# A change to a kernel

A Trainium2 kernel in raw Bass. Each change is traced through the code before it is run; then its result is given, and at the end why.

## The inputs

From the reference program:

~~~python
D_MODEL = 1024
BATCH = 1
SEQ = 1024
DEPTH = 1
CONV_WIDTH = D_MODEL // 2
RWKV_WIDTH = D_MODEL - CONV_WIDTH
RWKV_HEAD = 64
RWKV_HEADS = RWKV_WIDTH // RWKV_HEAD
CONV_K = 31
DECAY_LORA = 64
A_LORA = 64
GATE_LORA = 160
D_FF = 2816
FFN_CONV_K = 3
N_RWKV_IN = 3 * RWKV_WIDTH + DECAY_LORA + A_LORA + GATE_LORA
N_IN = 2 * CONV_WIDTH + N_RWKV_IN
RWKV_SPLITS = (RWKV_WIDTH, 2 * RWKV_WIDTH, 3 * RWKV_WIDTH,
               3 * RWKV_WIDTH + DECAY_LORA, 3 * RWKV_WIDTH + DECAY_LORA + A_LORA)
RMS_EPS = 1e-6
LN_EPS = 1e-5
LNX_EPS = 64e-5
DEPTH_2 = 2
HEAD_DIM = 64
ATTN_WIDTH = D_MODEL
N_Q_HEADS = ATTN_WIDTH // HEAD_DIM
N_KV_HEADS = N_Q_HEADS // 4
Q_PER_KV = N_Q_HEADS // N_KV_HEADS
KV_WIDTH = N_KV_HEADS * HEAD_DIM
WINDOW = 128
ATTN_BLOCK = 128
D_INNER = D_MODEL
SSM_HEAD_DIM = 64
N_SSM_HEADS = D_INNER // SSM_HEAD_DIM
N_SSM_GROUPS = 2
SSM_HEADS_PER_GROUP = N_SSM_HEADS // N_SSM_GROUPS
D_STATE = 128
CONV_WIDTH_2 = 4
CHUNK = 128
RMS_EPS_2 = 1e-5
def setup_inputs(seed=0):
    out = dict(first_inputs(seed))
    for name, value in second_inputs(seed + 1).items():
        if name != "x":
            out[name + "_2"] = value
    return out
def setup_inputs(seed=0):
    import zlib
    import numpy as np
    out = dict(_drawn_inputs(seed))
    spreads = {}
    factors = {'mix_post_g': 3.131,
     'conv_dw_b': 6.601,
     'conv_ln_g': 3.947,
     'conv_ln_b': 8.0,
     'w2': 4.409,
     'k_k': 4.347,
     'k_a': 3.777,
     'lnx_g': 5.781,
     'lnx_b': 8.0,
     'ffn_pre_g': 2.762,
     'ffn_post_g': 3.897,
     'ffn_dw_b': 6.919,
     'conv_b_2': 5.768,
     'd_skip_2': 2.752,
     'ssm_norm_w_2': 8.0,
     'sinks_2': 5.386}
    for name, (base, spread) in spreads.items():
        noise = np.random.default_rng([zlib.crc32(name.encode()), seed]).standard_normal(out[name].shape)
        drawn = base * np.exp(spread * noise) if base else spread * noise
        out[name] = __import__('jax').numpy.asarray(drawn.astype(out[name].dtype))
    for name, factor in factors.items():
        out[name] = (out[name] * factor).astype(out[name].dtype)
    return out
~~~

## The kernel

This version passes the check below. Parts that the changes do not touch are left out, as marked.

~~~python
from collections import namedtuple
from contextlib import ExitStack
import numpy as np
import concourse.bass as bass
from concourse import mybir
F32 = mybir.dt.float32
F32R = mybir.dt.float32r
ACT = mybir.ActivationFunctionType
ALU = mybir.AluOpType
AX = mybir.AxisListType.X
P = 128
T = 1024
D = 1024
TT = T // P
KT = D // P
# ... lines 16 to 20 left out
HD = 64
# ... lines 22 to 33 left out
DI = 1024
SH = DI // HD
SG = 2
HG = SH // SG
# ... lines 38 to 44 left out
IN_W = O_DT + SH
ALPHA = (2.0 * LAYERS) ** 0.25
CK2 = 4
COLS = {}
# ... lines 49 to 62 left out
]:
    CONSTS[_name] = (sum(n for _, n in CONSTS.values()), _n)
NCONSTS = sum(n for _, n in CONSTS.values())
def shape_constants():
    i, j = np.arange(P)[:, None], np.arange(P)[None, :]
    r, n = i % CH, np.arange(CH)[None, :]
    block = (r // BLK) == (n // BLK)
    parts = {
        "ident": i == j, "ones": i >= 0 * j, "headsel": (j % 32) == 2 * (j // 32) + i // HD,
        "headpick": np.concatenate([(i % 32) == 2 * q + j // HD for q in range(4)], axis=1),
        "incl_up": r <= n, "diag_up": block & (r < n), "incl_up_2": r <= n, "strict_up": r < n,
        "diag_low": block & (r > n), "off_low": ~block & (r > n), "ident_heads": r == n,
        "chunk_row": np.broadcast_to(np.arange(T) % CH != 0, (P, T)), "tri": i <= j,
        "neg_up": np.where(i > j, -1e30, 0.0), "minus_last": np.where((i == P - 1) & (j >= 0), -1.0, 0.0),
    }
    consts = np.concatenate([np.asarray(parts[n]).astype(np.float32) for n in CONSTS], axis=1)
    q, s = np.arange(P)[:, None], np.arange(2 * P)[None, :]
    dist = q - s + P
    slopes = 2.0 ** (-8.0 * np.arange(1, QH + 1) / QH)
    alibi = np.where((dist >= 0) & (dist < P), -8.0 * slopes[:, None, None] * dist, -1e30)
    return consts, np.ascontiguousarray(alibi.transpose(1, 0, 2).astype(np.float32))
def flat(ap):
    return ap.rearrange("p a b -> p (a b)")
def alloc(m, ctx, name, shape, dtype=F32):
    m.tensors += 1
    return ctx.enter_context(m.nc.sbuf_tensor(f"{name}_sb{m.tensors}", shape, dtype))
def on_the_right(m, ctx, name, shape):
    m.tensors += 1
    return ctx.enter_context(m.nc.sbuf_tensor(f"{name}_sb{m.tensors}", shape, F32, side="right"))
class Machine:
    def __init__(self, nc, t):
        self.nc, self.t = nc, t
        self.ctx = ExitStack()
        self.tensors = 0
        self.phases = 0
        self.used = []
def make(nc, t):
    m = Machine(nc, t)
    sb = lambda name, shape: alloc(m, m.ctx, name, shape)
    m.PS = m.ctx.enter_context(nc.psum_tensor("PS", [P, 8, 512], F32))
    m.cols = sb("cols", [P, NCOLS])
    m.consts = sb("consts", [P, NCONSTS])
# ... lines 105 to 111 stand in the diff
    return m
class Chain:
    def __init__(self, eng, sem):
        self.eng, self.sem, self.n = eng, sem, 0
    def __call__(self, ins):
        self.n += 1
        ins.then_inc(self.sem, 1)
        self.eng.wait_ge(self.sem, self.n)
def phase(m, names):
    m.phases += 1
    handles = [m.nc.alloc_semaphore(f"{n}_{m.phases}") for n in names.split()]
    m.used += handles
    return namedtuple("Signals", names)(*handles)
def recycle(m):
    m.nc.clear_and_free_semaphores(m.used)
    m.used = []
    m.nc.all_engine_barrier()
class AdaRows:
    signals = "k_in0 k_in1 k_in2 k_in3 k_in4 k_in5 k_in6 k_in7 rows rows_out columns biased"
    def __init__(self, m, s, sub, slots, bank, row):
        self.m, self.s, self.sub, self.slots, self.bank, self.row = m, s, sub, slots, bank, row
        self.k_in = [s.k_in0, s.k_in1, s.k_in2, s.k_in3, s.k_in4, s.k_in5, s.k_in6, s.k_in7]
    def load(self, sp, k):
        at = 3 * D * self.sub
        sp.dma_start(self.slots[k], self.m.t.ada_w[k * P:(k + 1) * P, at:at + 2 * D]).then_inc(self.k_in[k], 16)
    def products(self, pe):
        m = self.m
        for k in range(KT):
            pe.wait_ge(self.k_in[k], 16)
            for g in range(4):
                last = pe.matmul(m.PS[32 * g:32 * g + 32, self.bank, :], m.silu_c[:, k:k + 1].to_broadcast([P, 32]),
                                 self.slots[k][:, g * 512:(g + 1) * 512], start=k == 0, stop=k == KT - 1)
        last.then_inc(self.s.rows, 1)
    def move(self, act):
        act.wait_ge(self.s.rows, 1)
        self.m.nc.scalar.copy(self.row, self.m.PS[:, self.bank, :]).then_inc(self.s.rows_out, 1)
    def turn(self, pe):
        pe.wait_ge(self.s.rows_out, 1)
        for c in range(4):
            last = pe.transpose(self.m.PS[:, self.bank, c * P:(c + 1) * P], self.row[:, c * P:(c + 1) * P],
                                self.m.const("ident"))
        last.then_inc(self.s.rows, 1)
    def finish(self, dve):
# ... lines 155 to 159 left out
        m.nc.vector.tensor_tensor(by_group(both), turned, by_group(m.col("ada_b", 2 * KT * i, 2 * KT)), ALU.add
# ... lines 161 to 163 left out
        m.nc.vector.scalar_tensor_tensor(out=m.mod_scale[:, i], in0=both[:, KT:2 * KT], scalar=1.0,
                                         in1=m.col("pre_g", KT * i, KT), op0=ALU.add, op1=ALU.mult
                                         ).then_inc(s.columns, 1)
def bank2(m, b, rows=P):
    return m.PS[0:rows, 2 * b:2 * b + 2, :].rearrange("p a b -> p (a b)")
class NormedIn:
    signals = "in0 in1 in2 in3 in4 in5 in6 in7 sq eps rooted rstd normed turned high free low low_dve"
    ada_signals = " par_in ident_in const_in silu " + AdaRows.signals
    def __init__(self, m, src, norm, HH, HL, X, ev, junk, ada_room):
        self.m, self.src, self.norm, self.HH, self.HL = m, src, norm, HH, HL
        self.X, self.junk, self.ev = X, junk, ev.rearrange("p a (b c) -> p (a b) c", b=2)
        self.s = s = phase(m, self.signals + self.ada_signals)
        self.x_in = [s.in0, s.in1, s.in2, s.in3, s.in4, s.in5, s.in6, s.in7]
        self.ada = AdaRows(m, s, norm, ada_room[:-1], KT - 1, ada_room[-1])
        self.rstd, self.eps = m.small[:, TT:2 * TT], m.small[:, 2 * TT:2 * TT + 1]
        self.sums = m.small[:, 0:TT]
# ... lines 180 to 189 left out
            sp.dma_start(self.X[:, k], self.src[k * P:(k + 1) * P]).then_inc(self.x_in[k], 16)
        for k in range(TT // 2):
            rows(k)
        for k in range(KT):
            if k == KT - 2:
                first_weights(0)
            self.ada.load(sp, k)
        for k in range(TT // 2, TT):
            rows(k)
        first_weights(1)
        sp.dma_start(m.consts[:, P:NCONSTS], m.t.consts[:, P:NCONSTS]).then_inc(s.const_in, 16)
    def bank(self, n):
        return n if n < KT else (1, 3, 4, 5, 6, 7, 4, 5)[n - KT]
    def on_dve(self, n):
        return n % 3 == 0
    def low_done(self, eng, n):
        if self.on_dve(n):
            eng.wait_ge(self.s.low_dve, n // 3 + 1)
        else:
            eng.wait_ge(self.s.low, n - n // 3)
    def ready(self, pe, half, k):
        self.low_done(pe, half * KT + k)
    def turn(self, pe, n):
        m, half, k = self.m, n // KT, n % KT
        if half:
            pe.wait_ge(self.s.normed, TT)
            pe.wait_ge(self.s.free, (self.bank(n) if n < 2 * KT - 2 else n - 4) + 1)
        for j in range(4):
            last = pe.transpose(m.PS[:, self.bank(n), j * P:(j + 1) * P], self.X[:, 4 * half + j, k * P:(k + 1) * P],
                                m.const("ident"))
        last.then_inc(self.s.turned, 1)
    def tensor(self, pe):
        s = self.s
        pe.wait_ge(s.silu, 1)
        pe.wait_ge(s.ident_in, 16)
        pe.wait_ge(s.normed, TT // 2)
        for n in range(KT):
            if n == KT - 1:
                self.ada.products(pe)
                self.ada.turn(pe)
                pe.wait_ge(s.biased, 1)
            self.turn(pe, n)
# ... lines 232 to 238 stand in the diff
            if k:
                act.wait_ge(s.sq, k)
            nc.scalar.activation(self.junk, self.X[:, k], ACT.Square, accum_out=self.sums[:, k:k + 1]).then_inc(s.sq, 1)
            act.wait_ge(s.sq, k + 1)
            nc.scalar.activation(self.rstd[:, k:k + 1], self.sums[:, k:k + 1], ACT.Sqrt, scale=1.0 / D,
                                 bias=self.eps).then_inc(s.rooted, 1)
        for k in range(TT // 2):
            square(k)
        self.ada.move(act)
        act.wait_ge(s.columns, 2)
        for n in range(2 * KT):
            scale, shift = self.scale_shift(n)
            act.wait_ge(s.turned, n + 1)
            nc.scalar.activation(self.HH[self.at(n)], m.PS[:, self.bank(n), :], ACT.Identity, scale=scale, bias=shift
                                 ).then_inc(s.high, 1)
            if TT // 2 <= n + 2 < TT:
                square(n + 2)
    def vector(self, dve):
        m, s, v = self.m, self.s, self.m.nc.vector
        v.memset(self.eps, RMS_EPS).then_inc(s.eps, 1)
        def normalise(k):
            dve.wait_ge(s.rooted, k + 1)
            v.reciprocal(self.rstd[:, k:k + 1], self.rstd[:, k:k + 1]).then_inc(s.rstd, 1)
            dve.wait_ge(s.rstd, k + 1)
            v.tensor_scalar(self.X[:, k], self.X[:, k], self.rstd[:, k:k + 1], None, ALU.mult).then_inc(s.normed, 1)
        for k in range(TT // 2):
            normalise(k)
        self.ada.finish(dve)
        dve.wait_ge(s.columns, 2)
        for n in range(2 * KT):
            scale, shift = self.scale_shift(n)
            dve.wait_ge(s.high, n + 1)
            if n >= 4:
                self.low_done(dve, n - 4)
            v.tensor_scalar(self.ev[:, n % 4], m.PS[:, self.bank(n), :], scale, shift, ALU.mult, ALU.add
                            ).then_inc(s.free, 1)
            if self.on_dve(n):
                dve.wait_ge(s.free, n + 1)
                v.tensor_tensor(self.HL[self.at(n)], self.ev[:, n % 4], self.HH[self.at(n)], ALU.subtract
                                ).then_inc(s.low_dve, 1)
            if TT // 2 <= n + 1 < TT:
                normalise(n + 1)
# ... lines 281 to 298 left out
def in_projection(m, MIX, RKQ, V, LO, WA, G2, HH, HL, h):
    nc, t, PS = m.nc, m.t, m.PS
    with ExitStack() as ctx:
# ... lines 302 to 317 left out
        rows = width
# ... lines 319 to 403 left out
        def _(dve):
            v = nc.vector
            h.vector(dve)
            v.tensor_scalar(om[:], m.col("mu", 0, 15), -1.0, 1.0, ALU.mult, ALU.add).then_inc(s.om, 1)
# ... lines 408 to 410 left out
            def tap():
                q, k = taps.pop(0)
                out, u = MIX[:, q], U[:, q % 2, k:k + T]
                w = m.col("conv_w", q * CONV_K + k)
                if k == 0:
                    ins = v.tensor_scalar(out, u, w, m.col("conv_b", q), ALU.mult, ALU.add)
# ... lines 417 to 420 left out
            for n, (kind, i) in enumerate(jobs):
# ... lines 422 to 430 left out
                elif kind in ("rkv", "lora"):
# ... lines 432 to 435 left out
                    v.scalar_tensor_tensor(out=dst, in0=bank2(m, pair(n), r)[:, 0:T - 1],
                                           scalar=m.col("mu", at)[0:r], in1=dst, op0=ALU.mult, op1=ALU.add
# ... lines 438 to 442 left out
def mixing_operands(m, MIX, RKQ, LO, WA, GM, G2, A, CS, PC, bonus, LB):
# ... lines 444 to 446 left out
    with ExitStack() as ctx:
# ... lines 448 to 466 left out
        rows = lambda g: slice(32 * g, 32 * g + 32)
# ... lines 468 to 494 left out
        def _(pe):
# ... lines 496 to 508 left out
            def ada(j):
# ... lines 510 to 513 left out
                for g in range(4):
                    last = pe.matmul(PS[rows(g), bank, :], m.silu_c[:, k:k + 1].to_broadcast([P, 32]),
# ... lines 516 to 601 left out
        def _(act):
            def square(q):
                if q >= 2:
                    act.wait_ge(s.ss, q - 1)
                nc.scalar.activation(SQ[:, q % 2], K(q), ACT.Square, scale=m.col("k_k", q)).then_inc(s.sq, 1)
            def decay_and_rate(q):
                act.wait_ge(s.z, q + 1)
                nc.scalar.activation(CS[:, q], pair(0), ACT.Sigmoid, bias=m.col("w0", q)).then_inc(s.sig, 1)
                nc.scalar.activation(A[:, q], pair(1), ACT.Sigmoid, bias=m.col("a0", q)).then_inc(s.sig, 1)
# ... lines 611 to 658 left out
        def _(dve):
            v = nc.vector
            def first(q):
# ... lines 662 to 665 left out
                v.tensor_scalar(EX[:, q % 2, 0], A[:, q], m.col("k_a", q), om[:, q:q + 1], ALU.mult, ALU.add
# ... lines 667 to 694 left out
            for q in range(CT):
                v.tensor_scalar(Q(q), K(q), m.col("k_k", q), None, ALU.mult).then_inc(s.kq, 1)
            v.tensor_scalar(om[:], m.col("k_a", 0, CT), -1.0, 1.0, ALU.mult, ALU.add).then_inc(s.sel, 1)
            v.tensor_tensor(rk_sel[:], m.const("headsel").rearrange("p (q c) -> p q c", c=32),
                            m.col("r_k", 0, CT).unsqueeze(2).to_broadcast([P, CT, 32]), ALU.mult).then_inc(s.sel, 1)
# ... lines 700 to 718 left out
            v.tensor_tensor(by_group(both), turned, by_group(m.col("ada_b", 2 * KT, 2 * KT)), ALU.add
# ... lines 720 to 723 left out
            v.scalar_tensor_tensor(out=m.mod_scale[:, 1], in0=both[:, KT:2 * KT], scalar=1.0,
                                   in1=m.col("pre_g", KT, KT), op0=ALU.add, op1=ALU.mult)
# ... lines 726 to 734 left out
def rwkv_recurrence(m, RKQ, V, A, PC, LO, G2, bonus, MIX, LB, turned_rows, rows_ahead):
    nc, t, PS = m.nc, m.t, m.PS
    with ExitStack() as ctx:
# ... lines 738 to 745 left out
        S = alloc(m, ctx, "state", [P, 3, CT, HD])
# ... lines 747 to 755 left out
        LNX = LO[:, 0].rearrange("p (a c) -> p a c", a=2)
# ... lines 757 to 796 left out
        plan = [step for _, step in sorted(plan, key=lambda step: round(step[0], 3))]
        count, filled, emptied, before, last_in, done = {"act": 0, "dve": 0}, {}, {}, {}, {}, 0
# ... lines 799 to 824 left out
        def _(sp):
# ... lines 826 to 828 left out
            for i, row in enumerate((P2[:, 0], P4[:, 0])):
                sp.dma_start(row, t.w_out[(i + CT) * P:(i + CT + 1) * P]).then_inc(rows_ahead[i], 16)
# ... lines 831 to 1179 left out
class LastRows:
    def __init__(self, m, Y, Y2, GT, VB, LNX, st, out):
        self.m, self.Y, self.Y2, self.GT, self.VB, self.LNX, self.st, self.out = m, Y, Y2, GT, VB, LNX, st, out
# ... lines 1183 to 1201 left out
        rows = lambda i: self.LNX[:, i].rearrange("p (q c) -> p q c", q=CT)
# ... lines 1203 to 1222 left out
def out_projection(m, tiles, w, GM, X, dst, h, up, U, late, ahead, rows_ahead, values):
    nc, t, PS = m.nc, m.t, m.PS
    with ExitStack() as ctx:
# ... lines 1226 to 1229 left out
        tmp = alloc(m, ctx, "scaled", [P, 2, D])
# ... lines 1231 to 1318 left out
        def _(act):
            def part(n):
# ... lines 1321 to 1323 left out
                if q >= CT and not g:
                    i = q - CT
                    nc.scalar.activation(tiles[q], tiles[q], ACT.Silu, scale=m.col("conv_ln_g", i),
                                         bias=m.col("conv_ln_b", i)).then_inc(s.gate, 1)
# ... lines 1328 to 1371 left out
        def _(dve):
# ... lines 1373 to 1395 left out
            def gain(k):
# ... lines 1397 to 1399 left out
                v.scalar_tensor_tensor(out=tmp[:, k % 2], in0=bank2(m, k % G), scalar=rstd[:, k:k + 1],
                                       in1=GM, op0=ALU.mult, op1=ALU.mult).then_inc(s.ps_free, 1)
                dve.wait_ge(s.ps_free, k + 1)
                v.tensor_tensor(X[:, k], X[:, k], tmp[:, k % 2], ALU.add).then_inc(s.done, 1)
# ... lines 1404 to 1418 left out
class MidNorm:
    signals = ("squared rooted inverse normed turned high free "
               "low_dve low_pool")
    def __init__(self, m, X):
        self.m, self.X = m, X
        self.s = s = phase(m, self.signals)
        self.kept = [m.nc.alloc_semaphore(f"mid_row_{k}") for k in range(TT)]
        self.sums, self.rstd = m.small[:, 6 * TT:7 * TT], m.small[:, 7 * TT:8 * TT]
        self.eps = m.small[:, 2 * TT:2 * TT + 1]
# ... lines 1428 to 1482 left out
UP_SIGNALS = "raw0 raw1 raw_free ready high split tile_done ps_free tap2 chain silu mid"
def up_projection(m, MID, HH, HL, h, up, RAW, U, WH, WL, first_raw, first_loaded, first_split):
    nc, t, PS = m.nc, m.t, m.PS
    with ExitStack() as ctx:
# ... lines 1487 to 1493 left out
        col = lambda name, at: m.cols[:, bass.ds(at + COLS[name][0], 1)]
        def mixed_high(act, i, j):
            act.wait_ge(s.mid, i * 2 + j + 1)
            for c in range(2):
                ch = i * 2 + (j + c * FT)
                act.wait_ge(s.tile_done, i * 4 + 2 * j + c + 1 + 2)
                nc.scalar.activation(Z[:, c], bank2(m, 2 * j + c), ACT.Identity,
                                     scale=col("ffn_w", i * 6 + (j + c * FT) * 3 + 2), bias=col("ffn_b", ch)
                                     ).then_inc(s.tap2, 1)
            act.wait_ge(s.ps_free, i * 4 + 2 * j + 1 + 4)
            nc.scalar.activation(Z[:, 0], Z[:, 0], ACT.Silu).then_inc(s.silu, 1)
        def mixed(dve, i, j):
            v = nc.vector
            for c in range(2):
                n = 2 * j + c
                dve.wait_ge(s.tap2, i * 4 + n + 1)
                for tap in (1, 2):
                    z = Z[:, c, tap:T]
                    ins = v.scalar_tensor_tensor(out=z, in0=bank2(m, n)[:, 0:T - tap],
                                                 scalar=col("ffn_w", i * 6 + (j + c * FT) * 3 + 2 - tap),
# ... lines 1514 to 1518 left out
            dve.wait_ge(s.silu, i * 2 + j + 1)
# ... lines 1520 to 1625 left out
def down_projection(m, MID, GM, src, dst, ahead, dst_stored, W0, RAW, raw_in, split, up, mixed_high, mixed):
    nc, t, PS = m.nc, m.t, m.PS
    SLOTS, FIRST, LAST = 5, 3, 5
    with ExitStack() as ctx:
# ... lines 1630 to 1639 left out
        X = MID[:, 0:TT]
# ... lines 1641 to 1774 left out
class Ahead:
    def __init__(self, m, raw, layer, w, at):
        self.raw = raw
        self.src = w[:, at:at + P].rearrange("(k p) n -> p k n", p=P)
        self.ahead_in = m.nc.alloc_semaphore(f"ahead_in_{layer}")
    def load(self, sp):
        sp.dma_start(self.raw, self.src).then_inc(self.ahead_in, 16)
class Landing:
    def __init__(self, m, XB, AA, YS):
        self.XB, self.AA, self.YS = XB, AA, YS
        self.pieces = YS[:].rearrange("p a (b n) -> p (a b) n", n=NH)
        s = phase(m, "xb_in0 xb_in1 aa_in0 aa_in1 first_in0 first_in1 first_in2 first_in3 half_stored rest_stored")
        self.xb_in, self.aa_in = [s.xb_in0, s.xb_in1], [s.aa_in0, s.aa_in1]
        self.first_in = [s.first_in0, s.first_in1, s.first_in2, s.first_in3]
        self.half_stored, self.rest_stored = s.half_stored, s.rest_stored
# ... lines 1790 to 1795 left out
        last = pe.transpose(m.PS[:, bank, j * P:(j + 1) * P], X[:, 4 * half + j, k * P:(k + 1) * P], m.const("ident"))
    return last
class TurnedIn:
    def __init__(self, m, HH, HL, banks, ahead, last_row=None):
        self.m, self.HH, self.HL, self.banks, self.ahead = m, HH, HL, banks, ahead
        self.last_row = last_row
        self.s = phase(m, "turned high low inverse shifted row")
    def at(self, n):
        return slice(None), n % KT, slice(n // KT * NH, (n // KT + 1) * NH)
    def tensor(self, pe, half):
        m, s = self.m, self.s
        if half and self.last_row:
            pe.wait_ge(s.row, 1)
        for n in range(max(half * KT, self.ahead), half * KT + KT):
            held = [i for i in range(n) if self.banks[i] == self.banks[n]]
            if held:
                pe.wait_ge(s.low, held[-1] + 1)
            turn_rows(m, pe, m.HT, self.banks[n], n).then_inc(s.turned, 1)
    def ready(self, pe, half, k):
        pe.wait_ge(self.s.low, half * KT + k + 1)
    def high_ready(self, pe, half, k):
        pe.wait_ge(self.s.high, half * KT + k + 1)
    def scalar(self, act):
        for n in range(2 * KT):
            if n >= self.ahead:
                act.wait_ge(self.s.turned, n - self.ahead + 1)
            self.m.nc.scalar.copy(self.HH[self.at(n)], self.m.PS[:, self.banks[n], :]).then_inc(self.s.high, 1)
    def sync(self, sp):
        if self.last_row:
            sp.wait_ge(self.s.row, 1)
            sp.dma_start(self.last_row.dst, self.last_row.x).then_inc(self.last_row.stored, 16)
    def vector(self, dve):
        s, v, row = self.s, self.m.nc.vector, self.last_row
        for n in range(2 * KT):
            dve.wait_ge(s.high, n + 1)
            v.tensor_tensor(self.HL[self.at(n)], self.m.PS[:, self.banks[n], :], self.HH[self.at(n)],
                            ALU.subtract).then_inc(s.low, 1)
            if n == 0 and row:
                v.reciprocal(row.rstd, row.rstd).then_inc(s.inverse, 1)
                v.scalar_tensor_tensor(out=row.x, in0=row.x, scalar=row.minus_mean, in1=row.gain,
                                       op0=ALU.add, op1=ALU.mult).then_inc(s.shifted, 1)
                dve.wait_ge(s.inverse, 1)
                dve.wait_ge(s.shifted, 1)
                v.scalar_tensor_tensor(out=row.x, in0=row.x, scalar=row.rstd, in1=row.offset,
                                       op0=ALU.mult, op1=ALU.add).then_inc(s.row, 1)
class LastRow:
    def __init__(self, m, YS, dst, stored):
        self.x, self.dst, self.stored = m.HT[:, TT - 1], dst[(TT - 1) * P:TT * P], stored
# ... lines 1844 to 1856 stand in the diff
    def scalar_raw(self, act):
        s, nc = self.s, self.m.nc
        act.wait_ge(s.par_in, 32)
        nc.scalar.activation(self.rows[:, 1], self.rows[:, 1], ACT.Exp).then_inc(s.e, 1)
        act.wait_ge(s.ab, 1)
        nc.scalar.activation(self.tmp[:, 0], self.DT[:], ACT.Abs).then_inc(s.e, 1)
        act.wait_ge(s.e, 2)
        nc.scalar.activation(self.tmp[:, 1], self.tmp[:, 0], ACT.Exp, scale=-1.0).then_inc(s.e, 1)
    def scalar_sums(self, act):
        s, nc = self.s, self.m.nc
        act.wait_ge(s.sums, 1)
        nc.scalar.activation(self.EI[:], self.sums, ACT.Exp).then_inc(s.ex, 1)
        nc.scalar.mul(self.NA[:], self.sums, -1.0).then_inc(s.acs, 1)
    def scalar_ends(self, act):
        s, nc = self.s, self.m.nc
        act.wait_ge(s.last, 1)
        nc.scalar.activation(self.CD[:], self.ends, ACT.Exp).then_inc(s.ex, 1)
        act.wait_ge(s.ex, 3)
        nc.scalar.activation(self.DE[:], self.DE[:], ACT.Exp)
        act.wait_ge(s.turned, 1)
        nc.scalar.copy(self.tmp[:, 0], self.m.PS[:, 3, 0:TT * SH]).then_inc(s.ex, 1)
        act.wait_ge(s.ex, 4)
        act.dma_start(self.rows_d, self.tmp[:, 0]).then_inc(s.row_out, 16)
    def vector(self, dve):
        s, v = self.s, self.m.nc.vector
        do = Chain(dve, s.chain)
        ax, e, sv, z, poly = (self.tmp[:, i] for i in range(5))
        by_head = lambda ap: ap.rearrange("p (c h) -> p c h", h=SH)
        every = lambda row: row.unsqueeze(1).to_broadcast([P, TT, SH])
        dve.wait_ge(s.par_in, 32)
        v.tensor_tensor(by_head(self.DT[:]), by_head(self.DT[:]), every(self.rows[:, 0]), ALU.add).then_inc(s.ab, 1)
        dve.wait_ge(s.e, 3)
        do(v.tensor_scalar(sv, e, 2.0, None, ALU.add))
        do(v.reciprocal(sv, sv))
        do(v.tensor_tensor(sv, sv, e, ALU.mult))
        do(v.tensor_tensor(z, sv, sv, ALU.mult))
        do(v.tensor_scalar(poly, z, 2.0 / 17, 2.0 / 15, ALU.mult, ALU.add))
        for n in range(13, 0, -2):
            do(v.tensor_tensor(poly, poly, z, ALU.mult))
            do(v.tensor_scalar(poly, poly, 2.0 / n, None, ALU.add))
        do(v.tensor_tensor(poly, poly, sv, ALU.mult))
        do(v.scalar_tensor_tensor(out=self.DT[:], in0=self.DT[:], scalar=0.0, in1=poly, op0=ALU.max, op1=ALU.add))
        do(v.scalar_tensor_tensor(out=by_head(self.DA[:]), in0=by_head(self.DT[:]), scalar=-1.0,
                                  in1=every(self.rows[:, 1]), op0=ALU.mult, op1=ALU.mult))
        dve.wait_ge(s.acs, 1)
        dve.wait_ge(s.last, 1)
        dve.wait_ge(s.ex, 2)
        v.tensor_tensor(self.DE[:], self.ends, self.NA[:], ALU.add).then_inc(s.ex, 1)
    def tensor_sums(self, pe):
        pe.wait_ge(self.s.chain, 5 + 2 * 7 + 3)
        pe.matmul(self.sums, self.m.const("tri"), self.DA[:], start=True, stop=True).then_inc(self.s.sums, 1)
    def tensor_ends(self, pe):
        pe.wait_ge(self.s.acs, 1)
        pe.matmul(self.ends, self.m.const("minus_last"), self.NA[:], start=True, stop=True).then_inc(self.s.last, 1)
        pe.transpose(self.m.PS[:, 3, 0:TT * SH], self.NA[:], self.m.const("ident")).then_inc(self.s.turned, 1)
def projections_and_attention(m, layer, w, sinks, HH, HL, x, step, attn_d, xbc_d, gate_d, primed, land, w_out, src_stored):
    nc, t, PS = m.nc, m.t, m.PS
    G4 = 4
    with ExitStack() as ctx:
        KH = land.YS
        V = alloc(m, ctx, "v", [P, TT, KVW])
# ... lines 1918 to 1923 stand in the diff
        PT = alloc(m, ctx, "probs_turned", [P, 2, 2, G4 * P])
        SK = alloc(m, ctx, "sinks", [P, QH])
        MX, NM, DN, ES, RD = (alloc(m, ctx, n, [P, 2, G4]) for n in (
            "maxima", "minus_max", "sums", "sink_terms", "inverse_sums"))
        QT = m.HT[:, 0:4]
        AT = m.HT[:, 4:8]
        s = phase(m, "raw0 raw1 raw2 split wchain tile act_free dve_free tap silu stage0 stage1 bias0 bias1 sink_in "
                     "swapped scored biased neg exps rden chain probs turned moved0 moved1 outed gated "
                     "stored small small_free")
        raw_in, stage, bias_in = [s.raw0, s.raw1, s.raw2], [s.stage0, s.stage1], [s.bias0, s.bias1]
        block = ctx.enter_context(nc.Block())
        units = [(g, nb) for g in range(KVH) for nb in range(TT)]
        N = len(units)
        lo = lambda nb: P if nb == 0 else 0
        first = [("k", 0), ("k", 1), ("v", 0), ("v", 1), ("dt", 0), ("q", 0), ("q", 1), ("za", 0), ("za", 1)]
        rest = [("xbc", i) for i in range(XT)] + [("zs", i) for i in range(KT)]
        beside = []
        for g in range(KVH):
            ahead = [] if g == KVH - 1 else [("q", 2 * g + 2), ("q", 2 * g + 3), ("za", 2 * g + 2), ("za", 2 * g + 3)]
            beside += ahead + rest[:TT - len(ahead)]
            rest = rest[TT - len(ahead):]
        jobs = first + beside
        F = len(first)
        where = {job: n for n, job in enumerate(jobs)}
        column = {"q": O_Q, "k": O_K, "v": O_V, "za": O_ZA, "zs": O_ZS, "xbc": O_XBC, "dt": IN_W - P}
        staged = [job for job in jobs if job[0] in ("v", "dt", "xbc", "zs")]
        slot = {job: j % 2 for j, job in enumerate(staged)}
        before = {job: sum(o[0] in ("xbc", "zs") for o in staged[:j] if slot[o] == slot[job])
                  for j, job in enumerate(staged)}
        dve_jobs = [job for job in jobs if job[0] == "xbc"]
        act_jobs = [job for job in jobs if job[0] != "xbc"]
        def free(eng, n):
            if jobs[n][0] == "xbc":
                eng.wait_ge(s.dve_free, dve_jobs.index(jobs[n]) + 1)
            else:
                eng.wait_ge(s.act_free, act_jobs.index(jobs[n]) + 1)
        pair = lambda n: 2 + n % 2
        @block.sync
        def _(sp):
            x.sync(sp)
            step.sync(sp)
            sp.dma_start(SK[:], sinks.to_broadcast([P, QH])).then_inc(s.sink_in, 16)
            for n, (kind, i) in enumerate(jobs):
# ... lines 1967 to 2003 left out
        def _(pe):
# ... lines 2005 to 2029 left out
            def scores(u):
# ... lines 2031 to 2033 left out
                if u == 1:
                    pe.wait_ge(step.s.ex, 4)
# ... lines 2036 to 2067 left out
            for n, job in enumerate(first):
# ... lines 2069 to 2089 left out
                if job == ("za", 0):
                    pe.wait_ge(s.small_free, 2)
                    step.tensor_sums(pe)
            step.tensor_ends(pe)
# ... lines 2094 to 2130 left out
        def _(act):
# ... lines 2132 to 2147 left out
            def evacuate(n):
# ... lines 2149 to 2166 left out
                elif kind == "za":
# ... lines 2168 to 2170 left out
                    nc.scalar.activation(AT[:, i % 4], src, ACT.Silu).then_inc(s.act_free, 1)
                elif kind in ("v", "dt"):
                    nc.scalar.copy(st, src).then_inc(s.act_free, 1)
                elif kind == "zs":
                    nc.scalar.activation(st, src, ACT.Silu).then_inc(s.act_free, 1)
                    act.wait_ge(s.act_free, act_jobs.index((kind, i)) + 1)
                    store((kind, i))
                else:
                    ch = layer * XT + i
                    nc.scalar.activation(st, src, ACT.Identity, bias=m.col("conv_b_2", ch),
                                         scale=m.col("conv_w_2", ch * CK2 + CK2 - 1)).then_inc(s.tap, 1)
            def finish(n):
                job = jobs[n]
                if job[0] == "xbc":
                    act.wait_ge(s.dve_free, dve_jobs.index(job) + 1)
                    nc.scalar.activation(ST[:, slot[job]], ST[:, slot[job]], ACT.Silu).then_inc(s.silu, 1)
                    silus[0] += 1
                    act.wait_ge(s.silu, silus[0])
# ... lines 2189 to 2206 left out
            for n in range(F - 1):
# ... lines 2208 to 2212 left out
                if jobs[n] == ("q", 0):
                    act.wait_ge(s.small, 2)
                    nc.scalar.copy(step.DT[:].rearrange("p (l h) -> p l h", l=TT), PS[:, 0:2, :].rearrange(
                        "p a (b c) -> p (a b) c", b=4)[:, :, P - SH:P]).then_inc(s.small_free, 1)
                    step.scalar_raw(act)
                if jobs[n] == ("za", 0):
                    step.scalar_sums(act)
            step.scalar_ends(act)
# ... lines 2221 to 2234 left out
            act.wait_ge(step.s.row_out, 16)
        @block.vector
        def _(dve):
# ... lines 2238 to 2265 left out
            def taps(n):
# ... lines 2267 to 2271 left out
                for tap in range(1, CK2):
                    ins = v.scalar_tensor_tensor(out=st[:, tap:T], in0=bank2(m, pair(n))[:, 0:T - tap],
                                                 scalar=m.col("conv_w_2", ch * CK2 + CK2 - 1 - tap),
# ... lines 2275 to 2288 left out
            step.vector(dve)
# ... lines 2290 to 2302 left out
def state_space_and_mix(m, layer, d_skip, xbc_d, gate_d, rows_d, attn_d, y_d, src, w, ln_g, ln_b, dst, ahead,
                        DT, A, NA, EI, DE, CD, land, gates_stored, src_stored, dst_stored):
# ... lines 2305 to 2309 left out
    with ExitStack() as ctx:
# ... lines 2311 to 2314 left out
        E = alloc(m, ctx, "decays", [P, SLOTS, SH, P])
# ... lines 2316 to 2320 left out
        skip = alloc(m, ctx, "skip_rows", [P, 2, SH])
# ... lines 2322 to 2327 left out
        Y, S = YS[:, 0:2], YS[:, 2:4]
# ... lines 2329 to 2339 left out
        by_head = lambda ap: ap.rearrange("p (h c) -> p h c", h=SH)
        wide = lambda ap, c: ap[:, c * SH:(c + 1) * SH].unsqueeze(2).to_broadcast([P, SH, HD])
# ... lines 2342 to 2345 left out
        before = lambda u: u - 1 if u < FREE else u - 3
# ... lines 2347 to 2361 left out
        def _(sp):
            def rows(c):
                sp.dma_start(E[:, c % SLOTS], rows_d[c * SH:(c + 1) * SH].unsqueeze(0).to_broadcast([P, SH, P])
                             ).then_inc(row_in[c % SLOTS], 16)
            def rate_rows(c):
                if c >= 2:
                    sp.wait_ge(s.yo_out, c - 1)
                pairs = rows_d[c * SH:(c + 1) * SH].rearrange("(q a) t -> a q t", a=2)
# ... lines 2370 to 2380 left out
            def piece_of(i):
                part, q = i // KT, i % KT
                row, half = part // 2 * KT + q, part % 2
                return w[row * P:(row + 1) * P, half * NH:(half + 1) * NH]
# ... lines 2385 to 2394 left out
            sp.dma_start(skip, d_skip.to_broadcast([P, SH])).then_inc(s.skip_in, 16)
# ... lines 2396 to 2445 left out
        def _(pe):
# ... lines 2447 to 2485 left out
            def from_state(c):
                pe.wait_ge(s.st_out, c)
                pe.wait_ge(s.y, c)
                for h in range(SH):
# ... lines 2490 to 2499 left out
            def within(c):
# ... lines 2501 to 2503 left out
                for h in range(SH):
# ... lines 2505 to 2565 left out
        def _(pool):
# ... lines 2567 to 2575 left out
            def grow(c):
# ... lines 2577 to 2579 left out
                nc.gpsimd.tensor_tensor(by_head(S[:, (c + 1) % 2]), by_head(S[:, c % 2]), wide(CD, c), ALU.mult
# ... lines 2581 to 2604 left out
        def _(act):
# ... lines 2606 to 2646 left out
            def floors(c):
                e = E[:, c % SLOTS]
                act.wait_ge(row_in[c % SLOTS], 16 * (c // SLOTS + 1))
                for h in range(SH):
                    at = c * SH + h
                    nc.scalar.activation(e[:, h], e[:, h], ACT.Relu, bias=A[:, at:at + 1]).then_inc(s.floored, 1)
            def exps(c):
                e = E[:, c % SLOTS]
                act.wait_ge(s.floored, SH * (c + 1))
# ... lines 2656 to 2720 left out
        def _(dve):
# ... lines 2722 to 2762 left out
            def weigh(c):
                dve.wait_ge(s.exps, c + 1)
                dve.wait_ge(s.cb, c + 1)
                for g in range(SG):
                    e = E[:, c % SLOTS, 8 * g:8 * g + 8]
                    cb = BC[:, c % 2, (2 + g) * P:(3 + g) * P].unsqueeze(1).to_broadcast([P, SH // SG, P])
                    v.tensor_tensor(e, e, cb, ALU.mult).then_inc(s.masked, 1)
            def inputs(c):
# ... lines 2771 to 2774 left out
                v.tensor_tensor(by_head(XDT[:]), heads(X_ST), wide(DT, c), ALU.mult).then_inc(s.xdt, 1)
                v.tensor_tensor(by_head(XDE[:]), heads(X_ST), wide(DE, c), ALU.mult).then_inc(s.xde, 1)
# ... lines 2777 to 2785 left out
            def normalise(c):
                dve.wait_ge(s.spread, c + 1)
                for q in range(KT):
                    h = YT[:, c % 2, q]
                    ins = v.scalar_tensor_tensor(out=h, in0=h, scalar=m.col("norm_w_2", layer * KT + q),
# ... lines 2791 to 2793 left out
            v.tensor_scalar(A[:], NA[:], -1.0, None, ALU.mult).then_inc(s.kept, 1)
            v.tensor_tensor(DE[:], DE[:], DT[:], ALU.mult).then_inc(s.kept, 1)
# ... lines 2796 to 2875 left out
def first_block(m, gate, x_mid, dst, ahead, dst_stored):
    nc, t = m.nc, m.t
    with ExitStack() as whole:
        GM = [gate, on_the_right(m, whole, "gate", [P, D])[:]]
        with ExitStack() as mixing:
            MIX = alloc(m, mixing, "mix", [P, CT, T])
            V = alloc(m, mixing, "values", [P, CT, T])
            with ExitStack() as operands:
                WA = on_the_right(m, operands, "lora_w", [P, CW])
                G2 = on_the_right(m, operands, "g2", [P, 2, CW])
                LO = alloc(m, operands, "lora", [P, 3, T])
                RKQ = alloc(m, operands, "rkq", [P, 3 * CT, T])
                with ExitStack() as parts:
                    HH = alloc(m, parts, "h_high", [P, KT, T], F32R)
                    with ExitStack() as early:
                        ADA = alloc(m, early, "ada_rows", [P, KT, T])
                    HL = alloc(m, parts, "h_low", [P, KT, T], F32R)
# ... lines 2893 to 2898 left out
                    LB = alloc(m, inner, "ln_wide", [P, T])
                    PC = alloc(m, inner, "chunk_decay", [P, CT, T // CH])
                    bonus = alloc(m, inner, "bonus", [P, TT * RH])
                    mixing_operands(m, MIX, RKQ, LO, WA, GM, G2, m.HT[:, 0:CT], m.HT[:, CT:2 * CT], PC,
                                    bonus, LB)
                    rows_ahead = [nc.alloc_semaphore(f"out_weights_{i}") for i in range(2)]
                    late, ahead_rows = rwkv_recurrence(m, RKQ, V, m.HT[:, 0:CT], PC, LO, G2, bonus, MIX, LB, WA,
                                                       rows_ahead)
        recycle(m)
        with ExitStack() as mixed:
            tiles = [V[:, q] for q in range(CT)] + [MIX[:, q] for q in range(CT)]
            up = phase(m, UP_SIGNALS)
            U = alloc(m, mixed, "up_first", [P, 2, 2, KT, P], F32R)
            alloc(m, mixed, "values_till_read", [P, CT, T])
            X = alloc(m, mixed, "x_tokens", [P, TT, D])
            h = MidNorm(m, X)
            RAW = out_projection(m, tiles, t.w_out, GM[0], X, x_mid, h, up, U, late, ahead_rows,
                                 rows_ahead, V)
        with ExitStack() as ctx:
            MID = alloc(m, ctx, "mid", [P, FT, T])
            parts_0 = [alloc(m, ctx, n, [P, 2, KT, P], F32R) for n in ("up_high", "up_low")]
            with ExitStack() as parts:
                HH, HL = (alloc(m, parts, n, [P, KT, T], F32R) for n in ("h_high", "h_low"))
                first = phase(m, "raw0 raw1 split")
                first_loaded = [first.raw0, first.raw1]
                first_raw = gate.rearrange("p (a n) -> p a n", a=2)
                last_mixed = up_projection(m, MID, HH, HL, h, up, RAW, U, *parts_0,
                              first_raw,
                              first_loaded, first.split)
            down_projection(m, MID, GM[1], x_mid, dst, ahead, dst_stored, parts_0, first_raw, first_loaded, first.split,
                            up, *last_mixed)
def second_layer(m, i, src, dst, primed, after, src_stored, dst_stored, kept):
    t = m.t
    row = lambda ap: ap[i:i + 1]
    scratch = lambda name, tiles: m.nc.dram_tensor(f"{name}_{i}", (TT, P, tiles, P), F32, kind="Internal").ap()
    attn_d, xbc_d, gate_d = scratch("attn", KT), scratch("xbc", XT), scratch("gate", KT)
    y_d = scratch("state_out", KT)
    rows_d = m.nc.dram_tensor(f"running_sums_{i}", (TT * SH, P), F32, kind="Internal").ap()
    with ExitStack() as whole:
        DT, DA, NA, EI, DE, CD, XB, AA, YS = kept
        with ExitStack() as ctx:
            HH, HL = (alloc(m, ctx, n, [P, KT, T], F32R) for n in ("x_high", "x_low"))
# ... lines 2941 to 2947 stand in the diff
                            row(t.ln_b_2), dst, after, DT, DA, NA, EI, DE, CD, land, gates_stored, src_stored, dst_stored)
def hybrid_kernel(nc, t):
    m = make(nc, t)
    between = lambda name: nc.dram_tensor(name, (T, D), F32, kind="Internal").ap()
    x_mid, x1, x2 = between("after_mixing"), between("after_first_block"), between("after_first_layer")
    shared = on_the_right(m, m.ctx, "gate_or_weights", [P, D])[:]
    weights = [Ahead(m, shared.rearrange("p (k n) -> p k n", k=KT), i, t.w_in_2[i], O_K) for i in range(LAYERS)]
    rows_stored = [nc.alloc_semaphore(f"rows_stored_{i}") for i in range(LAYERS)]
    first_block(m, shared, x_mid, x1, weights[0], rows_stored[0])
    m.HT = alloc(m, m.ctx, "HT_2", [P, KT, T])
    recycle(m)
    kept = [alloc(m, m.ctx, n, [P, TT * SH]) for n in ("dt", "dta", "na", "ei", "de", "cd")]
    kept += [alloc(m, m.ctx, "xbc", [P, 2, XT, P]), alloc(m, m.ctx, "attn_raw", [P, 2, KT, P]),
             alloc(m, m.ctx, "y_and_state", [P, 4, DI])]
    second_layer(m, 0, x1, x2, weights[0], weights[1], rows_stored[0], rows_stored[1], kept)
    recycle(m)
    second_layer(m, 1, x2, t.out, weights[1], None, rows_stored[1], None, kept)
    m.ctx.close()
def laid_out(inputs):
    import numpy as _np
    a = {k: _np.ascontiguousarray(v) for k, v in inputs.items()}
    column = lambda v: v.reshape(-1, P).T
    taps = lambda w: _np.transpose(w.reshape(w.shape[0], -1, P), (2, 1, 0)).reshape(P, -1)
    mu = _np.zeros((15 * P,), a["rwkv_mu"].dtype)
    mu[:a["rwkv_mu"].shape[1]] = a["rwkv_mu"][0]
    ada = a["ada_b"][0].reshape(6, D)
    parts = {
        "c": column(a["c"][0]), "ada_b": _np.concatenate([column(ada[i]) for i in (0, 1, 3, 4)], axis=1),
        "pre_g": _np.concatenate([column(a["mix_pre_g"][0]), column(a["ffn_pre_g"][0])], axis=1),
        "mu": column(mu), "conv_b": column(a["conv_dw_b"][0]), "conv_ln_g": column(a["conv_ln_g"][0]),
        "conv_ln_b": column(a["conv_ln_b"][0]), "w0": column(a["w0"][0]), "a0": column(a["a0"][0]),
        "k_k": column(a["k_k"][0]), "k_a": column(a["k_a"][0]), "r_k": column(a["r_k"][0].reshape(-1)),
        "conv_w": taps(a["conv_dw_w"][0]), "ffn_b": column(a["ffn_dw_b"][0]), "ffn_w": taps(a["ffn_dw_w"][0]),
        "conv_b_2": _np.concatenate([column(a["conv_b_2"][i]) for i in range(LAYERS)], axis=1),
        "norm_w_2": _np.concatenate([column(a["ssm_norm_w_2"][i]) for i in range(LAYERS)], axis=1),
        "conv_w_2": _np.concatenate([taps(a["conv_w_2"][i]) for i in range(LAYERS)], axis=1),
    }
    consts, alibi = shape_constants()
    arrays = {
        "cols": _np.ascontiguousarray(_np.concatenate([parts[n] for n in COLS], axis=1)),
        "consts": consts, "alibi": alibi, "x": a["x"][0],
    }
    for name in ("ada_w", "w_in", "w_out", "w_up", "w_down", "w2", "a2", "g2"):
# ... lines 2991 to 2995 left out
    for name in ("dt_bias_2", "a_log_2", "d_skip_2", "sinks_2", "ln_g_2", "ln_b_2"):
        arrays[name] = a[name]
    return {k: _np.ascontiguousarray(v) for k, v in arrays.items()}
def kernel(**inputs):
# ... lines 3000 to 3005 left out
    tensors = {
        n: nc.dram_tensor(n, a.shape, _mybir.dt.from_np(a.dtype), kind="ExternalInput").ap()
# ... lines 3008 to 3014 left out
~~~

## The check

Each version is built for the chip and then run in the instruction-level simulator with its race detector on. The run must end, and the outputs must be finite and agree with the reference within bounds. A version can fail by a data race, a semaphore race, a deadlock, NaN or inf, wrong values, a read of memory that it has not written, or a refusal by the build. The simulator fills memory that was never written with NaN and refuses most reads of bytes that still belong to an earlier tile. The race detector takes semaphore waits and drains, with what follows from them, as order. Queue order serves between TensorE's matmuls and transposes, except in the row-tile case below; on another engine it does not order a compute instruction's write after an earlier compute instruction's read, whatever the distance. It also counts as data races, when nothing orders them, two engines on one PSUM bank and 32-partition quadrant, reads included; two matmuls from different row tiles of one tiling mode into one bank and quadrant; and two Pool instructions in which different Q7 cores both read or both write the same 16 partitions, the cores being counted from each operand's start partition. A wait on an engine's compute instruction covers its earlier compute instructions. Most reads of SBUF or PSUM bytes last written under another tensor's name are refused, padding included.

## Change 1, to the kernel above

~~~diff
--- before.py
+++ after.py
@@ -105,7 +105,7 @@
     m.mod_shift = sb("mod_shift", [P, 2, KT])
     m.mod_scale = sb("mod_scale", [P, 2, KT])
     m.small = sb("small", [P, 64])
-    m.silu_c = sb("silu_c", [P, KT])
+    m.silu_c = sb("silu_c", [P, 4 * KT])[:, 0:KT]
     m.HT = None
     m.col = lambda name, k=0, n=1: m.cols[:, COLS[name][0] + k:COLS[name][0] + k + n]
     m.const = lambda name: m.consts[:, CONSTS[name][0]:CONSTS[name][0] + CONSTS[name][1]]
@@ -232,7 +232,7 @@
     def scalar(self, act):
         m, s, nc = self.m, self.s, self.m.nc
         act.wait_ge(s.par_in, 16)
-        nc.scalar.activation(m.silu_c[:], m.col("c", 0, KT), ACT.Silu).then_inc(s.silu, 1)
+        nc.scalar.activation(m.silu_c, m.col("c", 0, KT), ACT.Silu).then_inc(s.silu, 1)
         act.wait_ge(s.eps, 1)
         def square(k):
             act.wait_ge(self.x_in[k], 16)
@@ -1844,13 +1844,14 @@
         self.minus_mean, self.rstd = (m.small[:, (i + 1) * TT - 1:(i + 1) * TT] for i in (2, 3))
         self.gain, self.offset = YS[:, 2], YS[:, 3]
 class StepSizes:
-    def __init__(self, m, ctx, dt_bias, a_log, DT, NA, EI, DE, CD, DA, rows_d):
+    def __init__(self, m, dt_bias, a_log, DT, NA, EI, DE, CD, DA, rows_d):
         self.m, self.dt_bias, self.a_log, self.rows_d = m, dt_bias, a_log, rows_d
         self.DT, self.NA, self.EI, self.DE, self.CD, self.DA = DT, NA, EI, DE, CD, DA
-        self.rows = alloc(m, ctx, "dt_rows", [P, 2, SH])
-        self.tmp = alloc(m, ctx, "dt_tmp", [P, 5, TT * SH])
         self.s = phase(m, "par_in ab e chain sums acs last ex turned row_out")
         self.sums, self.ends = m.PS[:, 0, 0:TT * SH], m.PS[:, 2, 0:TT * SH]
+    def place(self, ctx):
+        self.rows = alloc(self.m, ctx, "dt_rows", [P, 2, SH])
+        self.tmp = alloc(self.m, ctx, "dt_tmp", [P, 5, TT * SH])
     def sync(self, sp):
         sp.dma_start(self.rows[:, 0], self.dt_bias.to_broadcast([P, SH])).then_inc(self.s.par_in, 16)
         sp.dma_start(self.rows[:, 1], self.a_log.to_broadcast([P, SH])).then_inc(self.s.par_in, 16)
@@ -1918,6 +1919,7 @@
         RAW = land.XB[:].rearrange("p a k n -> p (a k n)").rearrange("p (s k n) -> p s k n", s=3, k=KT)
         WH = alloc(m, ctx, "w_high", [P, 2, KT, P], F32R)
         WL = alloc(m, ctx, "w_low", [P, 2, KT, P], F32R)
+        step.place(ctx)
         ST = alloc(m, ctx, "staged", [P, 2, T])
         BIAS = land.AA[:].rearrange("p a (g b) n -> p a g (b n)", g=G4)
         SC = alloc(m, ctx, "scores", [P, 2, G4, 2 * P])
@@ -2941,7 +2943,7 @@
             land = Landing(m, XB, AA, YS)
             x = (TurnedIn(m, HH, HL, AFTER_LAYER, KT, LastRow(m, YS, src, src_stored)) if i else
                  TurnedIn(m, HH, HL, AFTER_DOWN, AHEAD_IN_DOWN))
-            step = StepSizes(m, ctx, row(t.dt_bias_2), row(t.a_log_2), DT, NA, EI, DE, CD, DA, rows_d)
+            step = StepSizes(m, row(t.dt_bias_2), row(t.a_log_2), DT, NA, EI, DE, CD, DA, rows_d)
             gates_stored = projections_and_attention(m, i, t.w_in_2[i], row(t.sinks_2), HH, HL, x, step, attn_d, xbc_d,
                                                      gate_d, primed, land, t.w_out_2[i], src_stored)
         state_space_and_mix(m, i, row(t.d_skip_2), xbc_d, gate_d, rows_d, attn_d, y_d, src, t.w_out_2[i], row(t.ln_g_2),
~~~

### Trace

1. The hunks, in order.
   - `make`: `m.silu_c` becomes the first KT = 8 columns of a [P, 32] F32 tensor. The row goes from 32 to 128 bytes, and the name now holds an access pattern instead of a tensor.
   - `NormedIn.scalar`: the SiLU output is written `m.silu_c` instead of `m.silu_c[:]`.
   - `StepSizes.__init__`: loses `ctx` and the two allocations; a new `place(ctx)` makes `dt_rows` [P, 2, 16] (128 bytes) and `dt_tmp` [P, 5, 128] (2560 bytes).
   - `projections_and_attention`: calls `step.place(ctx)` after `WL` and before `ST`.
   - `second_layer`: drops `ctx` from the constructor call.
   No semaphore, PSUM bank or wait is altered.

2. Is `m.silu_c` legal where it is used? The writer is `nc.scalar.activation(m.silu_c, m.col("c", 0, KT), ACT.Silu)`. Its output is [128, 8], as is the input `m.cols[:, 0+...:8+...]`, so the shapes match. The readers printed are `m.silu_c[:, k:k + 1].to_broadcast([P, 32])` in `AdaRows.products` and in the `ada` of `mixing_operands`. Slicing an access pattern a second time is what `self.rstd[:, k:k + 1]` does on `m.small[:, TT:2 * TT]`, and broadcasting one is what `m.col("r_k", 0, CT).unsqueeze(2).to_broadcast(...)` does. For k = 0, 3 and 7 the columns read are 0, 3 and 7, all inside the 8 written.

3. Does the wider row break the partition rule? The Trainium skill's SBUF page says that dim 0 must step exactly one row of the tensor. The row is now 32 elements, and a slice of columns 0 to 8 keeps the step of 32 with a count of 8 along the partition. The stationary operand is one column repeated 32 times by a zero step along the free dim, and the start 4k bytes is a multiple of 4. Columns 8 to 31 are never written, but no printed line reads them. `pe.wait_ge(s.silu, 1)` precedes the first product, so order is as it was.

4. Space, first for the second-layer stage, which can be added up.
   - Common tensors: the columns in `laid_out` sum to 8+32+16+15+4·8+124+44+132+24+16+96 = 539, or 2156 bytes. The constants, with CH taken as 64, come to 3·128+512+7·64+1024+3·128 = 2752, or 11008 bytes. The modulation tensors are 128, `small` 256, `silu_c` now 128.
   - The sum of these is 13676 bytes.
   - `HT_2` 32768, six kept rows 3072, `xbc` 12288, `attn_raw` 8192, `y_and_state` 16384: 72704.
   - `HH` and `HL` 65536; `V` 8192; `WH` and `WL` 16384; `dt_rows` and `dt_tmp` 2688; `ST`, `SC`, `PT` 24576; `SK` 64; five small ones 160: 117600.
   - Right side, `gate_or_weights`: 4096.
   - The total is 13676 + 72704 + 117600 + 4096 = 208076 bytes, against about 208 KiB = 212992 usable. About 4.9 KB is left, more than alignment of a few small tensors takes.
   The move itself adds nothing. For the other stages the growth is 96 bytes; their totals rest partly on left-out allocations and cannot be formed.

5. Are `self.rows` and `self.tmp` defined before use? `__init__` now only calls `phase` and takes the PSUM views, and neither needs them. Uses are in `sync`, `scalar_raw`, `scalar_ends` and `vector`, called inside the block; `block = ctx.enter_context(nc.Block())` comes after `step.place(ctx)`. The constructor call passes row(dt_bias), row(a_log), DT, NA, EI, DE, CD, DA, rows_d: nine values for the nine parameters after `m`. The build meets no missing attribute or argument.

6. Lifetime: could the new `ctx` free the tensors while still in use? The context belongs to `projections_and_attention`, and the block is entered later, so it exits first. The last access of `dt_tmp` is `act.dma_start(self.rows_d, self.tmp[:, 0]).then_inc(s.row_out, 16)`, and the ACT stream has `act.wait_ge(step.s.row_out, 16)` as its last line in the block. The store has therefore read its source before the space is handed on. `state_space_and_mix` takes `rows_d` and the kept tensors, not `step`.

7. What moved in memory? Counted from the end of `HL`, earlier: `dt_rows` at 0, `dt_tmp` at 128, `V` at 2688, `WH` at 10880, `WL` at 19072, `ST` at 27264. Now: `V` at 0, `WH` at 8192, `WL` at 16384, `dt_rows` at 24576, `dt_tmp` at 24704, `ST` at 27264. `ST`, `SC`, `PT` and the rest stand where they did relative to `HL`. That matters because `gates_stored` is handed on to the next function, which suggests stores out of `ST` that may still be running; their source overlaps the same later tensors as before.

8. Could an old access race with the first writes at the moved addresses? An early one is `step.sync`: two loads into `dt_rows` with no wait of their own, in a place formerly part of `WL`. In layer 0 the preceding stage is the first block, closed by `recycle(m)` with `all_engine_barrier()`. What may still run includes the row stores of `down_projection` (`rows_stored[0]`). Their rows are `X = MID[:, 0:TT]`, the lowest 32 KiB after the common tensors, exactly where `HT_2` lies. The offset of `dt_rows` there is 72704 + 65536 + 24576 = 162816, far above it.

9. In layer 1 the preceding stage is `state_space_and_mix` of layer 0, again followed by `recycle(m)`. The row left to layer 1 is `m.HT[:, TT - 1]`, which `LastRow` finishes and stores from `HT_2`; that region is disjoint from `V`, `WH`, `WL` and the moved rows. Whether any other store runs past that block's end lies in left-out lines. The prefetch `Ahead.load` goes into `gate_or_weights` on the right, which did not move.

10. Are the moved tensors written under their own names before they are read? `dt_rows`: both halves are loaded, and both ACT and DVE have `wait_ge(s.par_in, 32)`, the full count of two loads. `dt_tmp`: slot 0 gets Abs, slot 1 Exp after `act.wait_ge(s.e, 2)`; DVE waits for `s.e` at 3, then writes `sv`, `z` and `poly` before reading them, each through `Chain`. The chain count stays 5 + 2·7 + 3 = 22, as in `tensor_sums`.

11. The uniform shift by 96 bytes after `silu_c`: does it separate tensors that share bytes by design, such as `MID` and `HT_2`? Both are placed after the same common tensors on the left, so both move together, and right-side tensors keep their places. Offsets stay multiples of 4, which is all the element-alignment rule requires.

12. Weighing: no fault has turned up. The riskiest new access is the load into the relocated `dt_rows`, closed against the compute of earlier stages by `m.nc.all_engine_barrier()` in `recycle`, against the row stores of steps 8 and 9 by its place, and against its readers by `wait_ge(s.par_in, 32)`. What remains is space in stages not fully printed, with growth of 96 bytes. The forecast is that the version passes.

Verdict before the run: it passes the check (chance of passing: 95 in 100).

### Result

The version passed the check. It also gave the right result on a Trainium2 chip.

## Why change 1 passed

A near version failed with a data race:

~~~text
RaceCondition: Single-core race (core 0)
WRITE(w_high_sb104) without proper synchronization with prior op READ(staged_sb83) that updates stage0_14 to 160, but this WRITE only waited on stage0_14 >= 144 since its last clear or decrement (32 increments before that are not counted). The prior op is SDMA packets on HWDGE queue of Activation (qActDynamicHW) engines 0,1,2,3,4,5,6,7,8,9,10,11,12,13,14,15 (#28 on engine 0).
[cut]
~~~

From that version to this one:

~~~diff
--- before.py
+++ after.py
@@ -1845,11 +1845,12 @@
         self.gain, self.offset = YS[:, 2], YS[:, 3]
 class StepSizes:
-    def __init__(self, m, ctx, dt_bias, a_log, DT, NA, EI, DE, CD, DA, rows_d):
+    def __init__(self, m, dt_bias, a_log, DT, NA, EI, DE, CD, DA, rows_d):
         self.m, self.dt_bias, self.a_log, self.rows_d = m, dt_bias, a_log, rows_d
         self.DT, self.NA, self.EI, self.DE, self.CD, self.DA = DT, NA, EI, DE, CD, DA
-        self.rows = on_the_right(m, ctx, "dt_rows", [P, 2, SH])
-        self.tmp = on_the_right(m, ctx, "dt_tmp", [P, 5, TT * SH])
         self.s = phase(m, "par_in ab e chain sums acs last ex turned row_out")
         self.sums, self.ends = m.PS[:, 0, 0:TT * SH], m.PS[:, 2, 0:TT * SH]
+    def place(self, ctx):
+        self.rows = alloc(self.m, ctx, "dt_rows", [P, 2, SH])
+        self.tmp = alloc(self.m, ctx, "dt_tmp", [P, 5, TT * SH])
     def sync(self, sp):
         sp.dma_start(self.rows[:, 0], self.dt_bias.to_broadcast([P, SH])).then_inc(self.s.par_in, 16)
@@ -1919,4 +1920,5 @@
         WH = alloc(m, ctx, "w_high", [P, 2, KT, P], F32R)
         WL = alloc(m, ctx, "w_low", [P, 2, KT, P], F32R)
+        step.place(ctx)
         ST = alloc(m, ctx, "staged", [P, 2, T])
         BIAS = land.AA[:].rearrange("p a (g b) n -> p a g (b n)", g=G4)
@@ -2942,5 +2944,5 @@
             x = (TurnedIn(m, HH, HL, AFTER_LAYER, KT, LastRow(m, YS, src, src_stored)) if i else
                  TurnedIn(m, HH, HL, AFTER_DOWN, AHEAD_IN_DOWN))
-            step = StepSizes(m, ctx, row(t.dt_bias_2), row(t.a_log_2), DT, NA, EI, DE, CD, DA, rows_d)
+            step = StepSizes(m, row(t.dt_bias_2), row(t.a_log_2), DT, NA, EI, DE, CD, DA, rows_d)
             gates_stored = projections_and_attention(m, i, t.w_in_2[i], row(t.sinks_2), HH, HL, x, step, attn_d, xbc_d,
                                                      gate_d, primed, land, t.w_out_2[i], src_stored)
~~~

The easiest thing to break was the place of `ST` ("staged"). Its last stores can outlive the block: `state_space_and_mix` receives `gates_stored`. By the printed allocations the order after `HL` was 2688 bytes of `dt_rows` and `dt_tmp`, then `V`, `WH`, `WL` (8192 each), so `ST` began at 27264. `step.place(ctx)` stands between `WL` and `ST`, so `ST` still begins at 24576 + 2688 = 27264.

The near version put both tensors `on_the_right`, so `ST` slid to 24576. Its message names a write of `w_high_sb104` against the read of `staged_sb83` that raises `stage0_14` to 160. There are 20 xbc and zs stores (12 + 8). Slot 0 takes ten of them, the last being ("zs", 7), so 160 is that final store, and the writer had waited only for 144.

That `w_high` is likely a tensor of `state_space_and_mix`; its allocation and waits are left out. The deciding rule, from the message, is that a write over bytes a DMA still reads must be ordered after that DMA, as by a wait for its full count. This version leaves the old overlap alone.

The `silu_c` view keeps a one-row partition step, the rule of the Trainium skill's SBUF page.

The trace in hindsight. The forecast was right. Step 7 decided it: `ST` stays at 27264 while V, WH and WL move down 2688, and stores from `ST` may outlive the block. Recounted: 539 columns, 2752 constants, 13676 + 72704 + 117600 + 4096 = 208076 bytes, leaving about 4,800; chain 22. Step 12 names the `dt_rows` load as riskiest; the near run points instead at `ST`. Steps 7, 8 and 9 lean on left-out lines for which stores outlive a stage, and step 4 leaves some space totals unformed. The pass settles space in every stage and those store doubts, in the simulator; the chip run also gave the right result.

To carry over. When allocations are moved between or within stacked scopes, compute the new offset of every tensor whose DMA may outlive its scope, and check which later tensor now lies over it and what full semaphore count its first writer waits for.
